# A change to a kernel

A Trainium2 kernel in Tile. Each change is traced through the code before it is run; then its result is given, and at the end why.

## The inputs

From the reference program:

~~~python
D_MODEL = 1024
BATCH = 1
SEQ = 512
DEPTH = 1
DEC_BATCH = 8
DEC_SEQ = 8
PAST_LEN = 4096
PAGE_SIZE = 128
CHUNK = 128
GM_WIDTH = D_MODEL
GM_GROUPS = 8
GM_GROUP_DIM = GM_WIDTH // GM_GROUPS
RET_HEADS = 8
RET_DK = D_MODEL // RET_HEADS
RET_DV = 2 * RET_DK
RET_QK = RET_HEADS * RET_DK
RET_V = RET_HEADS * RET_DV
D_FF = 2816
N_MOD = 9
EPS = 1e-6
ROPE_BASE = 10000.0
IN_SIZES = (GM_WIDTH, GM_WIDTH, RET_QK, RET_QK, RET_V, RET_V, D_MODEL, D_MODEL)
IN_COLS = sum(IN_SIZES)
SPLIT_POINTS = tuple(int(s) for s in np.cumsum(IN_SIZES)[:-1])
kernel_name = "hybrid_gmlp_retention_macaron_adaln_step"
_drawn_inputs = setup_inputs
def setup_inputs(seed: int = 0) -> dict:
    key = jax.random.key(seed)
    ks = jax.random.split(key, 32)
    f32 = jnp.float32
    def nrm(k, shape, scale):
        return jax.random.normal(k, shape, f32) * scale
    def gain(k, shape):
        return 1.0 + 0.02 * jax.random.normal(k, shape, f32)
    return {
        "x_prompt": nrm(ks[0], (BATCH, SEQ, D_MODEL), 1.0),
        "x_sample": nrm(ks[1], (DEC_BATCH, DEC_SEQ, D_MODEL), 1.0),
        "state_ret": nrm(ks[2], (DEPTH, DEC_BATCH, RET_HEADS, RET_DK, RET_DV), 0.5),
        "c_prompt": nrm(ks[3], (BATCH, D_MODEL), 1.0),
        "c_sample": nrm(ks[4], (DEC_BATCH, D_MODEL), 1.0),
        "w_ada": nrm(ks[5], (DEPTH, D_MODEL, N_MOD * D_MODEL), 0.5 * D_MODEL ** -0.5),
        "b_ada": nrm(ks[6], (DEPTH, N_MOD * D_MODEL), 0.01),
        "n1_g": gain(ks[7], (DEPTH, D_MODEL)),
        "w1_gate": nrm(ks[8], (DEPTH, D_MODEL, D_FF), D_MODEL ** -0.5),
        "w1_up": nrm(ks[9], (DEPTH, D_MODEL, D_FF), D_MODEL ** -0.5),
        "w1_down": nrm(ks[10], (DEPTH, D_FF, D_MODEL), D_FF ** -0.5),
        "nm_g": gain(ks[11], (DEPTH, D_MODEL)),
        "w_in": nrm(ks[12], (DEPTH, D_MODEL, IN_COLS), D_MODEL ** -0.5),
        "gm_ln_g": gain(ks[13], (DEPTH, GM_WIDTH)),
        "gm_ln_b": nrm(ks[14], (DEPTH, GM_WIDTH), 0.01),
        "gm_ws": nrm(ks[15], (DEPTH, GM_GROUPS, CHUNK, CHUNK), CHUNK ** -0.5),
        "gm_bs": gain(ks[16], (DEPTH, GM_GROUPS, CHUNK)),
        "w_a": nrm(ks[17], (DEPTH, GM_WIDTH, D_MODEL), GM_WIDTH ** -0.5),
        "w_b": nrm(ks[18], (DEPTH, RET_V, D_MODEL), RET_V ** -0.5),
        "w_o": nrm(ks[19], (DEPTH, D_MODEL, D_MODEL), D_MODEL ** -0.5),
        "n2_g": gain(ks[20], (DEPTH, D_MODEL)),
        "w2_gate": nrm(ks[21], (DEPTH, D_MODEL, D_FF), D_MODEL ** -0.5),
        "w2_up": nrm(ks[22], (DEPTH, D_MODEL, D_FF), D_MODEL ** -0.5),
        "w2_down": nrm(ks[23], (DEPTH, D_FF, D_MODEL), D_FF ** -0.5),
        "final_g": gain(ks[24], (D_MODEL,)),
    }
def setup_inputs(seed=0):
    import zlib
    import numpy as np
    out = dict(_drawn_inputs(seed))
    spreads = {}
    factors = {'n1_g': 8.0,
     'gm_ln_g': 20.668,
     'gm_ln_b': 43.274,
     'gm_bs': 172.276,
     'n2_g': 23.904,
     'final_g': 23.395,
     'w_b': 3.228}
    for name, (base, spread) in spreads.items():
        noise = np.random.default_rng([zlib.crc32(name.encode()), seed]).standard_normal(out[name].shape)
        drawn = base * np.exp(spread * noise) if base else spread * noise
        out[name] = __import__('jax').numpy.asarray(drawn.astype(out[name].dtype))
    for name, factor in factors.items():
        out[name] = (out[name] * factor).astype(out[name].dtype)
    return out
~~~

## The kernel

This version passes the check below. Parts that the changes do not touch are left out, as marked.

~~~python
from contextlib import ExitStack
import concourse.bass as bass
import concourse.tile as tile
from concourse import bass_utils, mybir
from concourse.masks import make_identity
from concourse._compat import with_exitstack
F32 = mybir.dt.float32
F32R = mybir.dt.float32r
AF = mybir.ActivationFunctionType
ALU = mybir.AluOpType
PSUM = bass.MemoryType.PSUM
DRAM = bass.MemoryType.DRAM
P = 128
D = 1024
KC = D // P
NP = 512
NB = 8
LS = 8
NS = NB * LS
T = NP + NS
# ... lines 21 to 23 left out
HEADS = 8
DV = 256
# ... lines 26 to 33 left out
HALF = (slice(0, H), slice(H, T))
# ... lines 35 to 73 left out
def layer_kernel(ctx: ExitStack, tc: tile.TileContext, a):
    nc = tc.nc
    PE, DVE, ACT, POOL = nc.tensor, nc.vector, nc.scalar, nc.gpsimd
# ... lines 77 to 83 left out
    def nm(s):
        count[0] += 1
        return f"{s}_{count[0]}"
# ... lines 87 to 92 left out
    def slot(shape, dt=F32):
        turn[1] += 1
        if now["slu"] and turn[1] % (NSLOT + NSLOT2) < NSLOT2:
            return now["slu"].tile(shape, dt, tag="c", name=nm("c"), bufs=NSLOT2)
        return now["sl"].tile(shape, dt, tag="c", name=nm("c"), bufs=now["slots"])
# ... lines 98 to 102 left out
        return pp.tile([P, 512], F32, tag="ps", name=nm("ps"), bufs=8)
# ... lines 104 to 122 left out
    def split_w(raw, eng=None):
        hi, lo = high_low(list(raw.shape[1:]))
        ACT.copy(out=hi, in_=raw)
        (eng or DVE).tensor_tensor(out=lo, in0=raw, in1=hi.bitcast(F32), op=ALU.subtract)
        return hi, lo
    def load_w(src, k0, kc, c0, cols, eng=None):
        return split_w(load_raw(src, k0, kc, c0, cols), eng)
    def split(hi, lo, src):
        ACT.copy(out=hi, in_=src)
        DVE.tensor_tensor(out=lo, in0=src, in1=hi.bitcast(F32), op=ALU.subtract)
    def run(order, steps):
        traced = nc.cur_bb.bb.instructions
        first = traced[-1]
        for s in order.split():
            steps.pop(s)()
# ... lines 138 to 157 left out
    def start(gen, delay=0.0):
        side.append([gen, delay])
        return gen
    def tick(us):
        for s in list(side):
            s[1] -= us
            while s in side and s[1] <= 0:
                try:
                    s[1] += next(s[0])
                except StopIteration:
                    side.remove(s)
    def finish(*gens):
        for s in list(side):
            if not gens or s[0] in gens:
                for _ in s[0]:
# ... lines 173 to 186 left out
    def ada_tile(shape=(P, 2, 512)):
        return adas.tile(list(shape), F32, tag="ada", name=nm("ada"), bufs=2)
# ... lines 189 to 194 left out
    POOL.memset(ones, 1.0)
    onesr = cst.tile([P, P], F32R, name="onesr")
    POOL.tensor_copy(out=onesr, in_=ones)
    epsT = cst.tile([P, 1], F32, name="epsT")
    POOL.memset(epsT, EPS)
# ... lines 200 to 202 left out
    POOL.memset(cs, 0.0)
    xtok = {}
    ss = cst.tile([P, 2, NT], F32, name="ss")
    POOL.memset(ss, 1.0)
    for i in range(2):
        for n in range(NT):
            rows = P if n < 4 else NS
            t = first.tile([rows, 512], F32, name=nm("xt"))
# ... lines 211 to 217 left out
    DVE.tensor_copy(out=cs[:, :, 0:9], in_=psc[:, 0:72].rearrange("p (k c) -> p k c", c=9))
# ... lines 219 to 223 left out
    def ada_copy(ps):
        M = now["M"]()
        ACT.copy(out=M, in_=ps)
# ... lines 227 to 238 left out
        DVE.tensor_tensor(out=dst, in0=t if len(dst.shape) == 3 else t.rearrange("p (m j) c -> p m j c", m=2),
                          in1=bias, op=ALU.add)
    def ada_end(ps, dst, bias):
        M = ada_copy(ps)
        yield 4.0
        ada_add(ada_turn(M), dst, bias)
    def ada_strip(s, pause=0.0):
        ps = bank()
        for kk in range(2):
            ws = [now["ada"]() for _ in range(2)]
            for i, w in enumerate(ws):
                k0 = 4 * kk + 2 * i
# ... lines 251 to 254 left out
            yield pause
            for g in range(4):
                ada_mm(ps, 4 * kk + g, ws[g // 2][:, g % 2, :])
        yield from ada_end(
            ps, mT[:, 4 * s:4 * s + 4, :], vec[:, 4 * s:4 * s + 4].unsqueeze(2).broadcast_to([P, 4, 9])
        )
        yield pause
    class First:
        def __init__(self, p):
            self.p, self.ws = p, []
            for k in range(KC):
# ... lines 266 to 273 left out
                self.ws.append(w)
        def mm(self):
            self.ps = bank()
            for k in range(KC):
                ada_mm(self.ps, k, self.ws[k])
        def copy(self):
            self.M = ada_copy(self.ps)
# ... lines 281 to 292 left out
    def ada_rest(strips, pause):
        for s in strips:
            yield from ada_strip(s, pause)
# ... lines 296 to 305 left out
        DVE.tensor_scalar(out=t, in0=mT[:, idx * 8:(idx + 1) * 8, :], scalar1=f, scalar2=None, op0=ALU.mult)
        return t
    def bl(ap):
        return ap.rearrange("p (b l) -> p b l", l=LS)
    def bc(ap):
        return ap.unsqueeze(2).broadcast_to([P, NB, LS])
    class Norm:
        def __init__(self, eng=POOL):
            self.eng, self.all = eng, None
            self.n, self.t, self.ps, self.r, self.u = [0, 0], ([], []), {}, {}, {}
        def square(self, x, h):
# ... lines 317 to 321 left out
            self.t[h].append(t)
            ACT.activation(out=t, in_=x[:, HALF[h]], func=AF.Square)
        def sum(self, h):
            t = self.t[h].pop(0)
# ... lines 326 to 341 left out
        def q(self, i, h):
# ... lines 343 to 346 left out
            elif i == 1:
# ... lines 348 to 351 left out
    def resid(x, ps, c, h, g):
# ... lines 353 to 357 left out
        if h == 1:
            u = tp.tile([P, NS], F32, tag="s", name=nm("s"), bufs=3)
            DVE.tensor_tensor(out=bl(u), in0=bl(ps[:, w:H]), in1=bc(g[:, c, 1:9]), op=ALU.mult)
            return lambda: POOL.tensor_tensor(out=x[:, NP:T], in0=x[:, NP:T], in1=u, op=ALU.add)
# ... lines 362 to 365 left out
    def proj(w, X, h, kc=KC, c0=0, ks=None, ps=None):
        ps = bank() if ps is None else ps
        wh, wl = w
        for k in ks or range(kc):
            xh, xl = X[k]
            for z, (s, m) in enumerate(((wh, xh), (wh, xl), (wl, xh))):
# ... lines 372 to 384 left out
    def memo(f):
        kept = []
        def get():
            if not kept:
                kept.append(f())
# ... lines 390 to 397 left out
    class Operands:
# ... lines 399 to 401 left out
        def x(self, p, r, cl):
            n = cl.stop - cl.start
            DVE.tensor_tensor(
                out=self.hb[:, 2 * p:2 * p + 2, cl], in0=x2(p)[:, :, cl],
                in1=r.unsqueeze(1).broadcast_to([P, 2, n]), op=ALU.mult,
            )
        def b(self, c, cl):
            t = self.hb[:, c, cl]
# ... lines 410 to 412 left out
        def s(self, p):
            c0, c1 = 2 * p, 2 * p + 2
            u4 = self.hb[:, c0:c1, NP:T].rearrange("p c (b l) -> p c b l", l=LS)
            s0 = self.sh * 8
            for m, op in ((self.g[:, c0:c1, 1:9], ALU.mult), (mT[:, s0 + c0:s0 + c1, 1:9], ALU.add)):
                DVE.tensor_tensor(out=u4, in0=u4, in1=m.unsqueeze(3).broadcast_to([P, 2, NB, LS]), op=op)
        def blocks(self, j):
            hb = self.hb
            return tuple(hb[:, c:c + 2, cl] for c in (2 * j, 4 + 2 * j) for cl in HALF)
# ... lines 422 to 426 left out
        def hi(self, name, j):
# ... lines 428 to 430 left out
            else:
                ACT.copy(out=hi, in_=src)
# ... lines 433 to 471 left out
    def norm_steps(st, n, O, h):
# ... lines 473 to 476 left out
        for p in range(4):
            st[f"x{p}{h}"] = lambda p=p: O.x(p, n.r[h], HALF[h])
            for c in range(2):
                if h:
                    st[f"b{p}{c}"] = lambda p=p, c=c: O.b(2 * p + c, slice(H, NP))
# ... lines 482 to 502 left out
    def prod(ps, w, x, fresh):
        (wh, wl), (xh, xl) = w, x
        for j in range(4):
            for z, (s, m) in enumerate(((wh, xh), (wh, xl), (wl, xh))):
# ... lines 507 to 510 left out
        tick(cost(4))
    def snap(ps, t=None):
        if t is None:
            t = now["sn"].tile([P, H], F32, tag="sn", name=nm("sn"), bufs=3)
        ACT.copy(out=t, in_=ps[:, :H])
        return t
    class Weights:
        def put_hi(self, names, src, neg=False):
# ... lines 519 to 521 left out
            else:
                ACT.copy(out=hl[:, 0], in_=src)
            self.hl[names] = hl, src, neg
        def put_lo(self, names):
# ... lines 526 to 532 left out
            for i, m in enumerate(names):
# ... lines 534 to 539 left out
        def finish_hi(self):
            self.G = slot([P, T], F32R), slot([P, T], F32R)
            ACT.copy(out=self.G[0], in_=self.g)
# ... lines 543 to 546 left out
    class Plain(Weights):
        def __init__(self, cols, n):
            self.cols, self.n, self.g, self.w, self.hl, self.raw = cols, n, None, {}, {}, []
            for z in range(2):
# ... lines 551 to 553 left out
                self.raw.append(t.rearrange("p m k c -> p m (k c)"))
# ... lines 555 to 562 left out
        def h0a(self):
            self.A = [bank() for _ in range(2)]
            for ps, w in zip(self.A, ("n11", "n21")):
                prod(ps, self.w[w], op("N11"), True)
        def snaps(self):
            self.s = [snap(ps, half() if self.n and i else None) for i, ps in enumerate(self.A)]
        def h1a(self):
            self.D = [bank() for _ in range(2)]
# ... lines 571 to 595 left out
    class Pair(Weights):
        def __init__(self, cols):
            self.cols, self.w, self.hl = cols, {}, {}
            self.p, self.q = (raw4([2, 4, P]) for _ in range(2))
# ... lines 600 to 704 left out
    def behind():
        while held:
            held.pop(0)()
    def stream(p, begun=False):
# ... lines 709 to 722 left out
        held.append(p.p4)
    class Down:
# ... lines 725 to 730 left out
        def hi(self, c):
            self.load(c)
            hl = self.home(c, [P, 2, self.n, P])
            ACT.copy(out=hl[:, 0], in_=self.raw[c])
# ... lines 735 to 747 left out
    def ffn(xs, wg, wu, wd, gate, p, home, last_down):
        ends = [sum(GROUPS[:i + 1]) for i in range(len(GROUPS))]
        G = [p[0].G, p[1].G]
        for i in range(2, FC + 1):
# ... lines 752 to 765 left out
            if i > 2:
                p[i - 1].p4()
                G.append(p[i - 1].G)
# ... lines 769 to 782 left out
            elif i in ends:
                for c, h in PLAIN:
                    resid_all(xs[c], proj(W[c], G, h, kc=n), c, h, gate())
                    tick(cost(n))
# ... lines 787 to 797 left out
    parts.append(First(2))
    pairs[1] = Plain(cols(w1, 1), 1)
    parts.append(First(3))
    pairs[2] = Pair(cols(w1, 2))
    junk = ada_tile()
    for i in range(2):
        for n in range(NT):
            m = P if n < 4 else NS
# ... lines 806 to 810 left out
    def turn_x(c):
# ... lines 812 to 816 left out
        PE.transpose(
            psS[:, c * NS:(c + 1) * NS], in_=xtok[4, c // 4][:, (c % 4) * P:(c % 4 + 1) * P],
            identity=ident[0:NS, 0:NS],
# ... lines 820 to 823 left out
    def diagonals():
        for n in range(NT):
            m = P if n < 4 else NS
            dg.append(half(w=P))
# ... lines 828 to 830 left out
    def rows():
        psR.extend(bank() for _ in range(2))
        for n in range(NT):
            m = P if n < 4 else NS
# ... lines 835 to 837 left out
    def rows_out():
        ACT.copy(out=rowr[:, 0:NP], in_=psR[0])
        ACT.copy(out=rowr[:, NP:T], in_=psR[1][:, 0:NS])
# ... lines 841 to 861 left out
    steps["dg"], steps["rw"], steps["rr"] = diagonals, rows, rows_out
    steps["xS"] = lambda: DVE.tensor_copy(
        out=xall[:, :, NP:T], in_=psS[:, 0:KC * NS].rearrange("p (c t) -> p c t", c=KC))
    for p in range(4):
        steps[f"mm{p}"], steps[f"M{p}"], steps[f"tr{p}"], steps[f"m{p}"] = (
            parts[p].mm, parts[p].copy, parts[p].turn, parts[p].add)
        steps[f"xr{p}"] = lambda p=p: O1().x(p, rowr, slice(0, T))
        for c in range(2):
            steps[f"b{p}{c}"] = lambda p=p, c=c: O1().b(2 * p + c, slice(0, NP))
# ... lines 871 to 881 left out
    win = a["w_in"][0]
    U0, V0, Q0, K0, RV0, RG0, GA0, GB0 = 0, 1024, 2048, 3072, 4096, 6144, 8192, 9216
    def two(c0, c1=None):
        return (win, c0), (win, c0 + P if c1 is None else c1)
# ... lines 886 to 894 left out
    class Kept:
        def __init__(self, func=None, dst=None):
            self.func, self.dst, self.t, self.left = func, dst, {}, [2, 2]
        def __getitem__(self, i):
            if i not in self.t:
                stream_slots()
                self.t[i] = slot([P, T])
# ... lines 902 to 904 left out
        def post(self, i, h, src):
            if self.func:
                ACT.activation(out=self.out(i, h), in_=src, func=self.func)
            elif src.tensor is not self[i].tensor:
                ACT.copy(out=self.out(i, h), in_=src)
            self.left[i] -= 1
            if not self.left[i]:
                POOL.dma_start(out=self.dst(i), in_=self[i])
    qkd = dr.tile([P, 2 * HEADS, T], F32, name="qkd")
    rgd = dr.tile([P, 2 * HEADS, T], F32, name="rgd")
# ... lines 915 to 918 left out
    def qk(hd):
        return two(Q0 + hd * P, K0 + hd * P), Kept(None, lambda i: qkd[:, 2 * hd + i])
    def rg(hd):
        return two(RG0 + hd * DV), Kept(AF.Silu, lambda i: rgd[:, 2 * hd + i])
# ... lines 923 to 928 left out
    def last_down1(W, product):
        finish(rest)
        gate, g, ps, rest_of = gate1m(), a2(), {}, {}
# ... lines 932 to 945 left out
        for n in ("Gh0", "Gl0", "Gh1", "Gl1"):
            ends.pop(n)
# ... lines 948 to 959 left out
        for h in range(2):
            norm_steps(steps, n2, O, h)
            def q2(h=h):
                n2.q(2, h)
                POOL.dma_start(out=rowd[:, HALF[h]], in_=n2.r[h])
# ... lines 965 to 970 left out
    xx = pool(xxreg, "xx", "right")
    XT = [xx.tile([P, 2, 2, T], F32R, tag="x", name=nm("xx"), bufs=4) for _ in range(KC // 2)]
    X.extend((XT[c // 2][:, 0, c % 2], XT[c // 2][:, 1, c % 2]) for c in range(KC))
    def operands_of_values():
        g = a2()
        row = slot([P, T])
        POOL.dma_start(out=row, in_=rowd)
        come = []
        for c in range(KC + 1):
            if c < KC:
                come.append(slot([P, T]))
                POOL.dma_start(out=come[c], in_=x1d[:, c])
            yield 6.0
            if c == 0:
                yield 14.0
                continue
            c, t = c - 1, come[c - 1]
            DVE.tensor_tensor(out=t, in0=t, in1=row, op=ALU.mult)
            yield 2.0
            ACT.activation(
                out=t[:, 0:NP], in_=t[:, 0:NP], func=AF.Identity, scale=g[:, c, 0:1], bias=mT[:, 24 + c, 0:1]
            )
            for m, op in ((g[:, c, 1:9], ALU.mult), (mT[:, 24 + c, 1:9], ALU.add)):
                DVE.tensor_tensor(out=bl(t[:, NP:T]), in0=bl(t[:, NP:T]), in1=bc(m), op=op)
            yield 4.0
            ACT.copy(out=X[c][0], in_=t)
            yield 4.0
            DVE.tensor_tensor(out=X[c][1], in0=t, in1=X[c][0].bitcast(F32), op=ALU.subtract)
            yield 6.0
    start(operands_of_values(), 4.0)
    start(ada_rest(range(10, 18), 8.0), 9.0)
    for w in (
        [qk(hd) for hd in range(1, HEADS)] + [rg(hd) for hd in range(2, HEADS)]
        + [gb(c) for c in range(0, KC, 2)] + [ga(c) for c in range(0, KC, 2)]
    ):
        stream(pair2(w))
    finish()
    accd = dr.tile([P, KC, T], F32, name="accd")
    lg = [1.0 - 2.0 ** (-5 - i) for i in range(HEADS)]
    rts, tks = [], {}
    def mix_pools():
        behind()
        ffn1.close()
        places.close()
        now["wraw"] = None
        now["sl"], now["slots"] = pool(tok_pools, "slt"), NSLOT
        rt = pool(st, "rt", "right")
        rope, qdS = rt.tile([P, 2, T], F32, name="rope"), rt.tile([P, 2, 160], F32, name="qdS")
        nc.sync.dma_start(out=rope, in_=a["rope"])
        POOL.memset(qdS, 0.0)
        selI = rt.tile([P, 2, NS], F32, name="selI")
        nc.sync.dma_start(out=selI, in_=a["selI"])
        rts.extend((rt, selI))
        tks["rope"], tks["qdS"] = rope, qdS
        for n, shape in (("stats", [P, NT, 2, 6]), ("mv", [P, NT, 2]), ("var", [P, NT]), ("rs", [P, NT]), ("t5", [P, NT])):
            tks[n] = rt.tile(shape, F32, name=n)
        POOL.memset(tks["mv"], 1.0)
        tks["hs"] = hs = rt.tile([P, KC, P], F32R, name="hs")
        for i in range(KC // 2):
            for z in range(2):
                POOL.tensor_copy(
                    out=hs[:, 2 * i:2 * i + 2, z * NS:(z + 1) * NS], in_=XT[i][:, z, :, NP:T].bitcast(F32)
                )
    def fetch(hd):
        t = [slot([P, T]) for _ in range(4)]
        for i in range(4):
            nc.sync.dma_start(out=t[i], in_=qkd[:, 2 * hd + i] if i < 2 else rgd[:, 2 * hd + i - 2])
        return t
    def rotary(x):
        rope, y = tks["rope"], slot([P, T])
        DVE.tensor_tensor(out=y[0:64], in0=x[64:128], in1=rope[64:128, 1], op=ALU.mult)
# ... lines 1042 to 1055 stand in the diff
        rv = []
        for n in range(4):
            ps = bank()
            i = 0
            for kk in range(KC):
                wh, wl = (w[:, kk % 4, :] for w in wv[kk // 4])
                xh, xl = (x[:, n * P:(n + 1) * P] for x in X[kk])
                for s, m in ((xh, wh), (xl, wh), (xh, wl)):
                    PE.matmul(ps[:, :DV], lhsT=s, rhs=m, start=i == 0, stop=i == 23)
                    i += 1
            if n % 2 == 0:
                rv.append(slot([P, 2, DV]))
            ACT.copy(out=rv[n // 2][:, n % 2, :], in_=ps[:, :DV])
            tick(24 * 0.109)
        rvs = rts[0].tile([P, DV], F32, tag="rvs", name=nm("rvs"), bufs=2)
        ps = bank()
        i = 0
        for kk in range(KC):
            for w in wv[kk // 4]:
                PE.matmul(ps[:, :DV], lhsT=tks["hs"][:, kk, :], rhs=w[:, kk % 4, :], start=i == 0, stop=i == 15)
                i += 1
        sw = half()
        ACT.copy(out=sw[0:NS, :DV], in_=ps[NS:P, :DV])
        ACT.copy(out=sw[NS:P, :DV], in_=ps[0:NS, :DV])
        DVE.tensor_tensor(out=rvs, in0=ps[:, :DV], in1=sw[:, :DV], op=ALU.add)
        tick(16 * 0.109)
        return rv, rvs
    def core(hd, q, k, rg, rv, rvs, OB):
        rt, selI = rts
        qdS = tks["qdS"]
        hc, S0 = tks["states"]
        ps = bank()
        for n in range(4):
            cl = slice(n * P, (n + 1) * P)
            PE.matmul(ps[:, cl], lhsT=k[:, cl], rhs=q[:, cl], start=True, stop=True)
        sc = slot([P, 4, P])
        DVE.tensor_tensor(
            out=sc, in0=ps.rearrange("p (n t) -> p n t", n=4),
            in1=hc[:, 0:P].unsqueeze(1).broadcast_to([P, 4, P]), op=ALU.mult,
        )
        ps = bank()
        PE.matmul(ps[0:NS, 0:NS], lhsT=k[:, NP:T], rhs=q[:, NP:T], start=True, stop=True)
        scs = rt.tile([NS, NS], F32, tag="scs", name=nm("scs"), bufs=2)
        DVE.tensor_tensor(out=scs, in0=ps[0:NS, 0:NS], in1=hc[0:NS, P:P + NS], op=ALU.mult)
        qd = slot([P, T])
        POOL.tensor_tensor(
            out=qd[:, 0:NP].rearrange("p (n t) -> p n t", n=4), in0=q[:, 0:NP].rearrange("p (n t) -> p n t", n=4),
            in1=hc[:, 192:320].unsqueeze(1).broadcast_to([P, 4, P]), op=ALU.mult,
        )
        POOL.tensor_tensor(
            out=qdS.rearrange("p g (b x) -> p g b x", x=40)[:, :, :, 0:LS],
            in0=q[:, NP:T].rearrange("p (g b l) -> p g b l", g=2, l=LS),
            in1=hc[:, 320:328].unsqueeze(1).unsqueeze(1).broadcast_to([P, 2, 4, LS]), op=ALU.mult,
        )
        ps = bank()
        for n in range(4):
            cl = slice(n * P, (n + 1) * P)
            PE.transpose(ps[:, cl], in_=k[:, cl], identity=ident)
        kd = slot([P, 4, P])
        ACT.activation(out=kd.rearrange("p n d -> p (n d)"), in_=ps, func=AF.Copy, scale=hc[:, 328:329])
        k2 = half(w=2 * P).rearrange("p (g z t) -> p g z t", g=2, z=4)
        POOL.tensor_copy(
            out=k2[:, :, 0:2], in_=k[:, NP:T].rearrange("p (z t) -> p z t", z=2).unsqueeze(1).broadcast_to([P, 2, 2, 32])
        )
        POOL.tensor_copy(
            out=k2[:, :, 2:4], in_=k[:, NP:T].rearrange("p (g t) -> p g t", g=2).unsqueeze(2).broadcast_to([P, 2, 2, 32])
        )
        ps = bank()
        for g in range(2):
            PE.transpose(ps[:, g * P:(g + 1) * P], in_=k2[:, g].rearrange("p z t -> p (z t)"), identity=ident)
        kx = half(F32R, 2 * P)
        ACT.activation(out=kx, in_=ps[:, 0:2 * P], func=AF.Copy, scale=hc[:, 329:330])
        vx = slot([P, 2, DV], F32R)
        ACT.copy(out=vx, in_=rvs.unsqueeze(1).broadcast_to([P, 2, DV]))
        for g in range(2):
            zk, zv = slice(64 + 32 * g, 96 + 32 * g), slice(96 - 32 * g, 128 - 32 * g)
            c = kx[zk, g * P:(g + 1) * P]
            DVE.scalar_tensor_tensor(
                out=c, in0=ps[zk, g * P:(g + 1) * P], scalar=hc[zk, 329:330], in1=c.bitcast(F32),
                op0=ALU.mult, op1=ALU.subtract,
            )
            DVE.tensor_tensor(out=vx[zv, g], in0=rvs[zk], in1=vx[zk, g].bitcast(F32), op=ALU.subtract)
        km = [slot([P, 4, P], F32R) for _ in range(2)]
        for g in range(2):
            POOL.tensor_tensor(
                out=km[g], in0=kx[:, g * P:(g + 1) * P].bitcast(F32).unsqueeze(1).broadcast_to([P, 4, P]),
                in1=hc[:, 330 + 4 * g:334 + 4 * g].unsqueeze(2).broadcast_to([P, 4, P]), op=ALU.mult,
            )
        yield 4.0
        S = []
        for n in range(4):
            ps = bank()
            PE.matmul(ps[:, :DV], lhsT=kd[:, n, :], rhs=rv[n // 2][:, n % 2, :], start=True, stop=True)
# ... lines 1149 to 1151 left out
            else:
                DVE.scalar_tensor_tensor(
                    out=t, in0=S[-1], scalar=lg[hd] ** P, in1=ps[:, :DV], op0=ALU.mult, op1=ALU.add
                )
            S.append(t)
        POOL.dma_start(out=a["ret_state_prompt"][0, 0, hd], in_=S[3])
        yield 4.0
# ... lines 1159 to 1162 left out
                PE.matmul(
                    pi[32 * z:32 * z + 32, 0:P], lhsT=qdS[:, g, 32 * bb:32 * bb + 32],
                    rhs=S0[2 * g + bb // 2][:, bb % 2, e * P:(e + 1) * P], start=bb == 0, stop=bb == 3,
                    tile_position=(0, 32 * z),
                )
        oi = half(w=P)
        ACT.copy(out=oi, in_=pi[:, 0:P])
        yield 2.0
        o = [slot([P, T]) for _ in range(2)]
        sq = [slot([P, T]) for _ in range(2)]
        for e in range(2):
            ps = bank()
            ins = [PE.matmul(ps[:, 0:NS], lhsT=rvs[0:NS, e * P:(e + 1) * P], rhs=scs, start=True, stop=False,
                             skip_group_check=True)]
            ins.append(PE.matmul(ps[:, 0:NS], lhsT=oi, rhs=selI[:, e, :], start=False, stop=True, skip_group_check=True))
            in_order(ins)
            ACT.copy(out=o[e][:, NP:T], in_=ps[:, 0:NS])
            ps = bank()
            ins = []
            for n in range(4):
                cl = slice(n * P, (n + 1) * P)
                ins.append(PE.matmul(
                    ps[:, cl], lhsT=rv[n // 2][:, n % 2, e * P:(e + 1) * P], rhs=sc[:, n, :],
                    start=n == 0, stop=n == 0, skip_group_check=True,
                ))
            for n in range(1, 4):
                cl = slice(n * P, (n + 1) * P)
                ins.append(PE.matmul(
                    ps[:, cl], lhsT=S[n - 1][:, e * P:(e + 1) * P], rhs=qd[:, cl],
                    start=False, stop=True, skip_group_check=True,
                ))
            in_order(ins)
            ACT.copy(out=o[e][:, 0:NP], in_=ps)
            ACT.activation(out=sq[e], in_=o[e], func=AF.Square)
            yield 2.0
        DVE.tensor_tensor(out=sq[0], in0=sq[0], in1=sq[1], op=ALU.add)
        sqr = [slot([P, T], F32R) for _ in range(2)]
        split(sqr[0], sqr[1], sq[0])
        yield 4.0
        for _ in range(2):
            OB.append((slot([P, T], F32R), slot([P, T], F32R)))
        ps = [bank() for _ in range(2)]
        for h in range(2):
            for e in range(2):
                PE.matmul(ps[h][:, :H], lhsT=onesr, rhs=sqr[e][:, HALF[h]], start=e == 0, stop=e == 1)
        r = tp.tile([P, T], F32, tag="all", name=nm("r"), bufs=1)
        u = slot([P, T])
        for h in range(2):
            ACT.activation(
                out=r[:, HALF[h]], in_=ps[h][:, :H], func=AF.Abs_reciprocal_sqrt, scale=1.0 / DV, bias=epsT
            )
        for j in range(4):
            p2 = bank()
            for i in range(2):
                PE.matmul(
                    p2[:, i * DV:(i + 1) * DV], lhsT=km[j // 2][:, j % 2 * 2 + i, :], rhs=vx[:, j // 2], start=True, stop=True
                )
            s2 = S0[j].rearrange("p b e -> p (b e)")
            DVE.scalar_tensor_tensor(out=s2, in0=s2, scalar=lg[hd] ** LS, in1=p2, op0=ALU.mult, op1=ALU.add)
            POOL.dma_start(
                out=a["ret_state_sample"][0, 2 * j:2 * j + 2, hd].rearrange("b d e -> d b e"), in_=S0[j]
            )
        yield 2.0
        DVE.scalar_tensor_tensor(out=u, in0=r, scalar=-0.5 / DV, in1=r, op0=ALU.mult, op1=ALU.mult)
        for h in range(2):
            DVE.scalar_tensor_tensor(
                out=u[:, HALF[h]], in0=ps[h][:, :H], scalar=DV * EPS, in1=u[:, HALF[h]], op0=ALU.add, op1=ALU.mult
            )
        DVE.scalar_tensor_tensor(out=r, in0=u, scalar=1.5, in1=r, op0=ALU.add, op1=ALU.mult)
        for e in range(2):
# ... lines 1233 to 1240 stand in the diff
        n = 8 // kc
        wb = load_w(a["w_b"][0], 2 * hds[0], kc, j * n * P, n * P)
        OB = [x for hd in hds for x in OBs[hd]]
        for c in range(n):
            t = slot([P, T])
            for h in range(2):
                ps = proj(wb, OB, h, kc=kc, c0=c * P)
                ACT.copy(out=t[:, HALF[h]], in_=ps[:, :H])
                tick(cost(kc))
            dst = accd[:, n * j + c, :]
            if hds[0] == 0:
                POOL.dma_start(out=dst, in_=t)
            else:
                POOL.dma_start(out=dst, in_=t, accum_op=ALU.add)
    v = {}
    vd = dr.tile([P, 2, NT, 512], F32, name="vd")
# ... lines 1257 to 1289 stand in the diff
            m = P if n < 4 else NS
            DVE.bn_aggr(out=mv[0:m, n, :], in_=tks["stats"][0:m, n])
        DVE.tensor_scalar(out=var, in0=mv[:, :, 1], scalar1=EPS, scalar2=None, op0=ALU.add)
        DVE.tensor_scalar(
            out=t5.bitcast(I32), in0=var.bitcast(I32), scalar1=1, scalar2=None, op0=ALU.logical_shift_right
        )
        DVE.tensor_scalar(
            out=rs.bitcast(I32), in0=t5.bitcast(I32), scalar1=-1.0, scalar2=float(0x5F3759DF),
            op0=ALU.mult, op1=ALU.add,
        )
        for _ in range(4):
            yield 1.5
            DVE.scalar_tensor_tensor(out=t5, in0=rs, scalar=-0.5, in1=rs, op0=ALU.mult, op1=ALU.mult)
            DVE.tensor_tensor(out=t5, in0=t5, in1=var, op=ALU.mult)
            DVE.scalar_tensor_tensor(out=rs, in0=t5, scalar=1.5, in1=rs, op0=ALU.add, op1=ALU.mult)
        for i in range(2):
            lng, lnb = slot([P, 512]), slot([P, 512])
            cl = slice(i * 512, (i + 1) * 512)
            nc.sync.dma_start(out=lng, in_=a["gm_ln_g"][0, cl].partition_broadcast(P))
            nc.sync.dma_start(out=lnb, in_=a["gm_ln_b"][0, cl].partition_broadcast(P))
            yield 4.0
            for n in range(NT):
                m = P if n < 4 else NS
                t = v[n, i]
                DVE.scalar_tensor_tensor(
                    out=t, in0=t, scalar=mv[0:m, n, 0:1], in1=lng[0:m], op0=ALU.subtract, op1=ALU.mult
                )
                DVE.scalar_tensor_tensor(
                    out=t, in0=t, scalar=rs[0:m, n:n + 1], in1=lnb[0:m], op0=ALU.mult, op1=ALU.add
                )
                POOL.dma_start(out=vd[0:m, i, n], in_=t)
                if n == 4:
                    POOL.dma_start(out=vout[:, cl], in_=t)
                yield 2.5
    def gate_u(g):
        wu = load_w(win, 0, KC, U0 + g * P, P)
        t = slot([P, T])
        for h in range(2):
            ps = proj(wu, X, h)
            ACT.activation(out=t[:, HALF[h]], in_=ps[:, :H], func=AF.Gelu_apprx_tanh)
# ... lines 1330 to 1378 stand in the diff
        for g in range(4 * i, 4 * i + 4):
            DVE.tensor_tensor(
                out=wd8[:, g, :].rearrange("p (b l) -> p b l", l=LS),
# ... lines 1382 to 1387 stand in the diff
    def mix(g):
        gs = slice(g % 4 * P, (g % 4 + 1) * P)
        w, b = wm[g // 4][:, g % 4], bs[g // 4][:, g % 4]
        ps = bank()
        for n in range(4):
            PE.matmul(ps[:, n * P:(n + 1) * P], lhsT=v[n, g // 4][:, gs], rhs=w, start=True, stop=True)
        p2 = bank()
        PE.matmul(p2[:, 0:NS], lhsT=v[4, g // 4][:, gs], rhs=wd8[:, g, :], start=True, stop=True)
        t = slot([P, T])
        DVE.tensor_tensor(
            out=t[:, 0:NP].rearrange("p (n t) -> p n t", n=4), in0=ps.rearrange("p (n t) -> p n t", n=4),
            in1=b.unsqueeze(1).broadcast_to([P, 4, P]), op=ALU.add,
        )
        DVE.tensor_tensor(
# ... lines 1402 to 1416 stand in the diff
            fetch_u(g + 2)
        tick(2.0)
        if g == 3:
            finish(prev)
            st.close()
            now["slu"] = pool(tok_pools, "slu")
        if g in (5, 6):
            out_b((HEADS - 1,), g - 5)
    sa, acc = [], []
    def gates_of(c):
        t = [slot([P, T]) for _ in range(3)]
        for d, src in zip(t, (gad, gbd, accd)):
            nc.sync.dma_start(out=d, in_=src[:, c])
        POOL.tensor_tensor(out=t[2], in0=t[2], in1=t[1], op=ALU.mult)
        sa.append(t[0])
        acc.append(t[2])
    gates_of(0)
    gates_of(1)
    now["xa"] = xx
    XT = [nine("xa", [P, 2, 2, T]) for _ in range(KC // 2)]
    X = [(XT[k // 2][:, 0, k % 2], XT[k // 2][:, 1, k % 2]) for k in range(KC)]
    xt2 = []
    def home_o(c, shape):
        if c < 2:
            return whl(shape[1:])
        if c < 5:
            return nine("xs1", shape)
        return home_wd(c, shape) if c < 7 else hb_pool.tile(shape, F32R, tag="wo", name=nm("wo"), bufs=1)
    Wo = Down(a["w_o"][0], 0, KC, home_o)
    late = []
    def merge(c, h):
        t = sa[c][:, HALF[h]]
        DVE.tensor_tensor(out=t, in0=t, in1=acc[c][:, HALF[h]], op=ALU.add)
        split(X[c][0][:, HALF[h]], X[c][1][:, HALF[h]], t)
    for pr in ([0], [1], [2], [3], [4], [5], [6, 7]):
        W = {c: load_w(a["w_a"][0], 0, KC, c * P, P) for c in pr}
        if len(pr) == 2:
            Wo[0]
            Wo[1]
        for h in range(2):
            for c in pr:
                ps = proj(W[c], OA, h)
                t = sa[c][:, HALF[h]]
                DVE.tensor_tensor(out=t, in0=ps[:, :H], in1=t, op=ALU.mult)
                if len(pr) == 2:
                    merge(c, h)
                tick(cost(KC))
        if len(pr) == 1:
            late.append(pr[0])
        while len(late) > (2 if pr[0] < 4 else 0):
            c = late.pop(0)
            for h in range(2):
                merge(c, h)
        for c in pr:
            if c + 2 < KC:
                gates_of(c + 2)
    def x2(p):
        return xt2[p]
    finish()
    now["slu"] = None
    tok_pools.close()
    ffn2, st = ExitStack(), ExitStack()
    hreg, greg = ExitStack(), ExitStack()
    xp = pool(st, "xp2", "right")
    for p in range(KC // 2):
        xt2.append(xp.tile([P, 2, T], F32, tag="x", name=nm("x2"), bufs=4))
        nc.sync.dma_start(out=xt2[p], in_=x1d[:, 2 * p:2 * p + 2, :])
    xs = [xt2[c // 2][:, c % 2] for c in range(KC)]
    now["xs1"], now["sn"], now["whs"] = pool(ffn2, "xs1"), pool(ffn2, "sn"), pool(ffn2, "whs")
    now["wraw"] = pool(ffn2, "raw")
# ... lines 1487 to 1519 left out
    def tok_part(n, cs):
        m = P if n < 4 else NS
# ... lines 1522 to 1527 left out
    def tok_end(n):
        m = P if n < 4 else NS
        cl = slice(n * P, n * P + m)
        ps = bank()
        PE.matmul(ps[0:m, 0:2], lhsT=n4.all[:, cl], rhs=ones[:, 0:2], start=True, stop=True)
# ... lines 1533 to 1535 left out
        DVE.scalar_tensor_tensor(out=t, in0=r, scalar=-0.5 / D, in1=r, op0=ALU.mult, op1=ALU.mult)
        DVE.scalar_tensor_tensor(out=t, in0=ps[0:m, 0:1], scalar=D * EPS, in1=t, op0=ALU.add, op1=ALU.mult)
        DVE.scalar_tensor_tensor(out=r, in0=t, scalar=1.5, in1=r, op0=ALU.add, op1=ALU.mult)
        dst = a["y_prompt"][0, cl] if n < 4 else a["y_sample"].rearrange("b l d -> (b l) d")
# ... lines 1540 to 1547 left out
    def early_tokens():
        for n in range(2):
            tok_part(n, range(KC))
            tok_end(n)
            yield 0.0
# ... lines 1553 to 1561 left out
    def last_down2(W, product):
        warm(AF.Abs_reciprocal_sqrt)
        ahead = {(0, 0): 2, (0, 1): 3, (1, 0): 6, (1, 1): 7, (2, 1): 4, (3, 1): 5}
        for c, h in LAST:
# ... lines 1566 to 1569 left out
            tick(cost(W.n))
# ... lines 1571 to 1581 left out
_OUTS = [
    ("y_prompt", (1, NP, D)),
    ("y_sample", (NB, LS, D)),
    ("ret_state_prompt", (1, 1, HEADS, P, DV)),
    ("ret_state_sample", (1, NB, HEADS, P, DV)),
    ("gmlp_v_sample", (1, NB, LS, D)),
]
_PLAIN = ["x_prompt", "x_sample", "state_ret", "w_ada", "w1_gate", "w1_up", "w1_down",
          "w_in", "gm_ln_g", "gm_ln_b", "gm_bs", "w_a", "w_b", "w_o", "w2_gate", "w2_up", "w2_down"]
def shape_constants():
# ... lines 1592 to 1594 left out
    pos = np.concatenate([np.arange(NP), np.tile(4096 + np.arange(LS), NB)]).astype(f32)
# ... lines 1596 to 1599 left out
    hconst = np.zeros((HEADS, P, 338), f32)
    i = np.arange(P)
    j = np.arange(NS)
    scale = P ** -0.5
    for h in range(HEADS):
        g = 1.0 - 2.0 ** (-5 - h)
        d = i[None, :] - i[:, None]
        hconst[h, :, 0:P] = np.where(d >= 0, g ** np.maximum(d, 0), 0.0) * scale
        d = j[None, :] - j[:, None]
        same = (j[None, :] // LS) == (j[:, None] // LS)
        hconst[h, 0:NS, P:P + NS] = np.where((d >= 0) & same, g ** np.maximum(d, 0), 0.0) * scale
        hconst[h, :, 192:320] = (g ** (i + 1.0))[None, :]
        hconst[h, :, 320:328] = (g ** (np.arange(LS) + 1.0))[None, :]
        hconst[h, :, 328] = g ** (P - 1.0 - i) * scale
        hconst[h, :, 329] = g ** (LS - 1.0 - i % LS) * scale
        for b in range(NB):
            z = np.array([1, 0, 1, 1] if b < 4 else [0, 1, 1, 1])[i // 32]
            hconst[h, :, 330 + b] = z * ((i % 32) // LS == b % 4)
    gmc = np.zeros((P, P + NS), f32)
    gmc[:, 0:P] = i[None, :] >= i[:, None]
    gmc[0:NS, P:] = same & (j[None, :] >= j[:, None])
    selI = np.zeros((P, 2, NS), f32)
    for r in range(P):
        selI[r, (r // 32) % 2, 32 * (r // 64) + r % 32] = 1.0
    return {"selI": selI, "rope": rope, "hconst": hconst, "gmc": gmc}
def arrays_of(inputs):
# ... lines 1626 to 1629 left out
    arrays["gm_wsT"] = np.ascontiguousarray(np.asarray(inputs["gm_ws"])[0].transpose(2, 0, 1))
# ... lines 1631 to 1633 left out
def kernel(**inputs):
# ... lines 1635 to 1648 left out
    return tuple(r.results[0][f"out_{name}_dram"] for name, _ in _OUTS)
~~~

## The check

Each version is built for the chip and then run in the instruction-level simulator with its race detector on. The run must end, and the outputs must be finite and agree with the reference within bounds. A version can fail by a data race, a semaphore race, a deadlock, NaN or inf, wrong values, a read of memory that it has not written, or a refusal by the build. The simulator fills memory that was never written with NaN and refuses most reads of bytes that still belong to an earlier tile. Tile gives a tile its slot at its first write; tiles of one tag take their slots in the order in which the code first writes them, while other ready work may be reordered; a deadlock over slots is found when the kernel is built.

## Change 1, to the kernel above

~~~diff
--- before.py
+++ after.py
@@ -1042,14 +1042,14 @@
         DVE.tensor_tensor(out=y[64:128], in0=x[0:64], in1=rope[0:64, 1], op=ALU.mult)
         DVE.tensor_tensor(out=x, in0=x, in1=rope[:, 0], op=ALU.mult)
         POOL.tensor_tensor(out=x, in0=x, in1=y, op=ALU.add)
-    def states(hd, queue):
+    def states(hd):
         rt = rts[0]
         hc = rt.tile([P, 338], F32, tag="hc", name=nm("hc"), bufs=2)
-        queue.dma_start(out=hc, in_=a["hconst"][hd])
+        nc.sync.dma_start(out=hc, in_=a["hconst"][hd])
         S0 = []
         for j in range(4):
             t = rt.tile([P, 2, DV], F32, tag="S0", name=nm("S0"), bufs=4)
-            queue.dma_start(out=t, in_=a["state_ret"][0, 2 * j:2 * j + 2, hd].rearrange("b d e -> d b e"))
+            nc.sync.dma_start(out=t, in_=a["state_ret"][0, 2 * j:2 * j + 2, hd].rearrange("b d e -> d b e"))
             S0.append(t)
         tks["states"] = hc, S0
     def values_of(hd, wv):
@@ -1233,8 +1233,6 @@
             POOL.tensor_tensor(out=o[e], in0=o[e], in1=rg[e], op=ALU.mult)
             DVE.tensor_tensor(out=o[e], in0=o[e], in1=r, op=ALU.mult)
             split(OB[e][0], OB[e][1], o[e])
-        if hd + 1 < HEADS:
-            states(hd + 1, nc.scalar)
         yield 0.0
     def out_b(hds, j):
         kc = 2 * len(hds)
@@ -1257,33 +1255,36 @@
     ud = dr.tile([P, KC, T], F32, name="ud")
     vout = a["gmlp_v_sample"][0].rearrange("b l d -> (b l) d")
     I32 = mybir.dt.int32
-    def values(i):
-        ws = [load_w(win, 2 * kk, 2, V0 + i * 512, 512) for kk in range(4)]
+    def values(i, z):
+        ws = [load_w(win, 4 * kk, 4, V0 + i * 512 + z * 256, 256) for kk in range(2)]
+        cl = slice(z * 256, (z + 1) * 256)
         for n in range(NT):
             ps = bank()
             for kx in range(KC):
-                w = ws[kx // 2]
+                w = ws[kx // 4]
                 if n < 4:
                     xh, xl = (x[:, n * P:(n + 1) * P] for x in X[kx])
                     terms = ((xh, w[0]), (xl, w[0]), (xh, w[1]))
                 else:
                     terms = ((tks["hs"][:, kx, :], w[0]), (tks["hs"][:, kx, :], w[1]))
-                for z, (s, m) in enumerate(terms):
+                for y, (s, m) in enumerate(terms):
                     PE.matmul(
-                        ps, lhsT=s, rhs=m[:, kx % 2, :], start=kx == 0 and z == 0,
-                        stop=kx == KC - 1 and z == len(terms) - 1,
+                        ps[:, :256], lhsT=s, rhs=m[:, kx % 4, :], start=kx == 0 and y == 0,
+                        stop=kx == KC - 1 and y == len(terms) - 1,
                     )
             m = P if n < 4 else NS
-            t = slot([m, 512])
+            if z == 0:
+                v[n, i] = slot([m, 512])
+            t = v[n, i][:, cl]
             if n < 4:
-                ACT.activation(out=t, in_=ps, func=AF.Gelu_apprx_tanh)
+                ACT.activation(out=t, in_=ps[:, :256], func=AF.Gelu_apprx_tanh)
             else:
-                ACT.copy(out=t, in_=ps[NS:P])
-                DVE.tensor_tensor(out=t, in0=ps[0:NS], in1=t, op=ALU.add)
+                ACT.copy(out=t, in_=ps[NS:P, :256])
+                DVE.tensor_tensor(out=t, in0=ps[0:NS, :256], in1=t, op=ALU.add)
                 ACT.activation(out=t, in_=t, func=AF.Gelu_apprx_tanh)
-            v[n, i] = t
-            DVE.bn_stats(out=tks["stats"][0:m, n, i, :], in_=t)
-            tick(24 * 0.216)
+            if z:
+                DVE.bn_stats(out=tks["stats"][0:m, n, i, :], in_=v[n, i])
+            tick((24 if n < 4 else 16) * 0.109)
     def layer_norm():
         mv, var, rs, t5 = (tks[n] for n in ("mv", "var", "rs", "t5"))
         for n in range(NT):
@@ -1330,49 +1331,61 @@
             tick(cost(KC))
         POOL.dma_start(out=ud[:, g], in_=t)
     mix_pools()
-    states(0, nc.sync)
-    coming, prev, OBs = fetch(0), None, []
+    states(0)
+    rows, prev, OBs = {0: fetch(0)}, None, []
+    def beside(hd):
+        if hd < 2:
+            yield lambda: values(hd, 0)
+            yield lambda: values(hd, 1)
+        elif hd % 2 == 0:
+            for j in range(4):
+                yield lambda j=j: out_b((hd - 2, hd - 1), j)
+        elif hd < HEADS - 1:
+            for g in range(2 * hd - 6, 2 * hd - 2):
+                yield lambda g=g: gate_u(g)
     for hd in range(HEADS):
-        mine = coming
         wv = [load_w(win, 4 * i, 4, RV0 + hd * DV, DV) for i in range(2)]
-        coming = hd + 1 < HEADS and fetch(hd + 1)
         if hd:
-            for x in mine[:2]:
-                rotary(x)
+            states(hd)
         rv, rvs = values_of(hd, wv)
         if hd == 0:
-            for x in mine[:2]:
+            for x in rows[0][:2]:
                 rotary(x)
-        else:
+        OBs.append([])
+        q, k, *gates = rows.pop(hd)
+        prev = core(hd, q, k, gates, rv, rvs, OBs[hd])
+        start(prev, 0.5)
+        if hd == 2:
+            start(layer_norm(), 1.0)
+        work = list(beside(hd))
+        for i, f in enumerate(work):
+            f()
+            if i == 0 and hd + 1 < HEADS:
+                rows[hd + 1] = fetch(hd + 1)
+            if i == len(work) - 2 and i:
+                for x in rows[hd + 1][:2]:
+                    rotary(x)
+        if len(work) == 2:
+            for x in rows[hd + 1][:2]:
+                rotary(x)
+        if hd + 1 < HEADS:
             finish(prev)
-        OBs.append([])
-        prev = core(hd, mine[0], mine[1], mine[2:], rv, rvs, OBs[hd])
-        start(prev, 0.5)
-        if hd < 2:
-            values(hd)
-            if hd:
-                start(layer_norm(), 1.0)
-        elif hd % 2 == 0:
-            for j in range(4):
-                out_b((hd - 2, hd - 1), j)
-        elif hd < 6:
-            for g in range(2 * hd - 6, 2 * hd - 2):
-                gate_u(g)
+        if hd == HEADS - 2:
+            gmc = slot([P, P + NS])
+            nc.sync.dma_start(out=gmc, in_=a["gmc"])
+            wm, bs = ([slot([P, 4, P]) for _ in range(2)] for _ in range(2))
+            ws8, wd8 = slot([NS, 8, LS]), slot([NS, 8, NS])
+            for b in range(NB):
+                nc.sync.dma_start(out=ws8[b * LS:(b + 1) * LS], in_=a["gm_wsT"][0:LS, :, 0:LS])
+            for i in range(2):
+                nc.sync.dma_start(out=wm[i], in_=a["gm_wsT"][:, 4 * i:4 * i + 4])
+                nc.sync.dma_start(out=bs[i], in_=a["gm_bs"][0, 4 * i:4 * i + 4].partition_broadcast(P))
     VT = [xx.tile([P, 4, T], F32, tag="x", name=nm("v"), bufs=4) for _ in range(3)]
     for i in range(2):
         for n in range(NT):
             m, z = P if n < 4 else NS, NT * i + n
             v[n, i] = VT[z // 4][0:m, z % 4, 0:512]
             nc.sync.dma_start(out=v[n, i], in_=vd[0:m, i, n])
-    gmc = slot([P, P + NS])
-    nc.sync.dma_start(out=gmc, in_=a["gmc"])
-    wm, bs = ([slot([P, 4, P]) for _ in range(2)] for _ in range(2))
-    ws8, wd8 = slot([NS, 8, LS]), slot([NS, 8, NS])
-    for b in range(NB):
-        nc.sync.dma_start(out=ws8[b * LS:(b + 1) * LS], in_=a["gm_wsT"][0:LS, :, 0:LS])
-    for i in range(2):
-        nc.sync.dma_start(out=wm[i], in_=a["gm_wsT"][:, 4 * i:4 * i + 4])
-        nc.sync.dma_start(out=bs[i], in_=a["gm_bs"][0, 4 * i:4 * i + 4].partition_broadcast(P))
     us, OA = {}, []
     def masks(i):
         DVE.tensor_tensor(out=wm[i], in0=wm[i], in1=gmc[:, 0:P].unsqueeze(1).broadcast_to([P, 4, P]), op=ALU.mult)
@@ -1382,6 +1395,8 @@
                 in0=ws8[:, g, :].unsqueeze(1).broadcast_to([NS, NB, LS]),
                 in1=gmc[0:NS, P:P + NS].rearrange("p (b l) -> p b l", l=LS), op=ALU.mult,
             )
+    masks(0)
+    masks(1)
     def fetch_u(g):
         us[g] = slot([P, T])
         nc.sync.dma_start(out=us[g], in_=ud[:, g])
@@ -1402,15 +1417,13 @@
             out=bl(t[:, NP:T]), in0=bl(p2[:, 0:NS]),
             in1=b[:, 0:LS].unsqueeze(1).broadcast_to([P, NB, LS]), op=ALU.add,
         )
-        POOL.tensor_tensor(out=t, in0=t, in1=us[g], op=ALU.mult)
+        (POOL if g % 2 else DVE).tensor_tensor(out=t, in0=t, in1=us[g], op=ALU.mult)
         OA.append((slot([P, T], F32R), slot([P, T], F32R)))
         split(OA[-1][0], OA[-1][1], t)
     fetch_u(0)
     fetch_u(1)
     out_b((HEADS - 2,), 0)
-    masks(0)
     out_b((HEADS - 2,), 1)
-    masks(1)
     for g in range(8):
         mix(g)
         if g + 2 < 8:
~~~

### Trace

1. The hunks in order.
 - `states(hd)`: loses its queue argument; `hc` (tag `hc`, 2 bufs) and four `S0` (tag `S0`, 4 bufs) load on the sync queue.
 - `core`: the tail call `states(hd + 1, nc.scalar)` is removed.
 - `values(i, z)`: works on 256-column halves, touching weights [P,4,256], `ps[:, :256]`, `v[n, i]` (tag `c`) and `stats`.
 - Head loop: `rows` dict, `beside`, `fetch` and `rotary` moved, `finish(prev)` at the end of each head, `layer_norm` started at head 2.
 - Constants `gmc`, `wm`, `bs`, `ws8`, `wd8` (tag `c`) are taken at head 6; both `masks` calls run directly after the VT loads.
 - `mix`: even groups multiply by `us[g]` on DVE.

2. `states`. Who sets `tks["states"]` before each core reads it? `states(0)` precedes the loop, and `if hd: states(hd)` precedes `values_of`. Core hd is a generator, so `hc, S0 = tks["states"]` executes at its first advance, for heads 0 to 6 in a tick of head hd's work or in `finish(prev)`. Both come before `states(hd + 1)`. For head 7 there is no later call. The contents are right for every head.

3. S0 slots. `states(1)` first-writes four S0 tiles, whose slots belong to head 0. The last accesses of those are the `scalar_tensor_tensor` on `s2` and the POOL DMA out, both traced before `finish(prev)` ends head 0. For their S0 slots these loads wait only on earlier-traced work, so no cycle appears there. The core makes no read of S0 after those DMAs.

4. `values` weights. `load_w(win, 4 * kk, 4, V0 + i*512 + z*256, 256)`, kk=0,1: K tiles 0-3 and 4-7. In the loop kx=0 takes ws[0] row 0, kx=3 ws[0] row 3, kx=4 ws[1] row 0, kx=7 ws[1] row 3. This is correct. The tile shape equals that of `wv` (`4 * i, 4, ..., DV` with DV=256), and 4x256 equals the former 2x512 elements; two pairs are live where four were.

5. `values` name clash: the inner loop formerly reused `z`. It now runs on `y`, with `start=kx == 0 and y == 0`, so the outer `z` survives to `if z == 0`. The stop falls on the last term of kx=7, for three terms or two. One group per bank, [128,256] fp32 = 1 KiB, inside a 2 KiB bank.

6. Half writes of `v`. For z=0 the slot is made and columns 0-255 written; z=1 writes 256-511 of the same `v[n, i]`. Is any half read unwritten? `bn_stats` runs only `if z`, on all 512 columns. `layer_norm` reads `v` after head 1. For n=4, m=64: ACT copies `ps[NS:P, :256]` to partitions 0-63, DVE adds `ps[0:NS, :256]` with one PSUM input, ACT applies the gelu. Both halves get all three. This holds for i=0 and i=1.

7. `beside` by head.
 - hd=0,1: two `values` calls, bound to the parameter `hd`.
 - hd=2: four `out_b((0,1), j)`; hd=4: (2,3); hd=6: (4,5).
 - hd=3: gate_u 0..3; hd=5: 4..7.
 - hd=7: `hd < HEADS - 1` is false, so empty.
 All eight `ud` groups and all head pairs match the old loop. `out_b` at hd=2 needs OBs[0] and OBs[1], both filled because `finish(prev)` closed core 1.

8. Is each q and k rotated exactly once? Head 0: after `values_of`. For hd=0, len=2: `i == 0 and i` is false, and the following `if len(work) == 2` rotates rows[1], fetched at i=0. For hd=2, len=4: fetch(3) at i=0, rotary at i=2. For hd=6: fetch(7), rotary at i=2. For hd=7 nothing is fetched, and `rows.pop(7)` found its entry. Once each.

9. Names. `rows` was a function earlier, but `steps["rw"]` bound the object when assigned, and no printed closure calls `rows` afterwards. `q, k, *gates` gives two gates from four tiles. `q` and `k` become locals of the kernel; no printed closure relies on outer ones.

10. `layer_norm` timing. It starts at hd=2 with delay 1.0, after all of `v` and `stats` exist. Its yields sum to 6 + 2*(4 + 12.5) = 39. Head 2's `out_b` calls and then head 3's `values_of` and `gate_u` tick. `cost` is left out, but `values_of` alone ticks 4*2.616 + 1.744 = 12.2 per head, so heads 3 to 7 give 61. It therefore finishes before `v[n, i]` is rebound to VT, and the vd writes are traced before the vd loads.

11. Slot pressure, tag `c`. `NSLOT` is left out, so only the change in demand can be set down. Could a core tile wait for OB0, whose last reader is `out_b` with a `t` slot later in tag order? That would be a build deadlock if the pool were short. At core 2's middle the new code holds `v` 10, OB0/OB1 8, later gates 2, rows[3] 4, rv 2, plus about 13 core tiles, near 39. The old code held rows[3] too, from before `values_of(2)`, plus `lng`/`lnb`, with `layer_norm` some 12 us further along, so about four `v` tiles fewer. The net growth is a few slots. Core 1 is now wholly finished first. During head 1 the new order has all ten `v` tiles by the first half, some of them earlier than before, with rows[2] fetched somewhat later. This is the one place not closed by a printed line.

12. Constants at head 6. Six of the seven slots are written there (`wd8` only in `masks`). In the old code core 7 was started and then these tiles were written before it advanced, so core 7 already ran beside them. By then `v` has left its slots. The added span is `values_of(7)`, with OB6 4 and rows[7] 4 live, well under the head-2 demand.

13. `masks`. `gmc`, `wm[i]` and `ws8` are written by sync DMAs traced earlier, all 64 partitions of `ws8` by eight DMAs of 8 rows. `masks(0)` and `masks(1)` fill `wd8` groups 0-3 and 4-7 before `mix(0)` reads them. Correct.

14. `mix` multiply on DVE: `t` and `us[g]` are both SBUF [P,T] F32, a legal operand pair starting at partition 0. Tile orders it against the adds before and the split after.

15. VT: three tiles on tag `x` reuse X slots; the last X readers are `values_of(7)` and the gate work, all traced before. `hs` is a separate tile.

16. Weighing. Data flow, indices, PSUM groups and engine rules close. The riskiest new access is `bn_stats` over the half-written `v[n, i]`, closed by `if z:`. The remaining doubt is a deadlock over tag `c` around heads 1 and 2, where demand rises by a few slots against an unseen `NSLOT`. The forecast is a pass, with a deadlock as the leading alternative.

Verdict before the run: it passes the check (chance of passing: 73 in 100).

### Result

The version passed the check. It also gave the right result on a Trainium2 chip.

## Why change 1 passed

A near version produced NaN or inf:

~~~text
NonfiniteError: ud_8310 has 73728 nan elements, 100%
~~~

From that version to this one:

~~~diff
--- before.py
+++ after.py
@@ -1340,8 +1340,8 @@
         elif hd % 2 == 0:
             for j in range(4):
-                yield lambda: out_b((hd - 2, hd - 1), j)
+                yield lambda j=j: out_b((hd - 2, hd - 1), j)
         elif hd < HEADS - 1:
             for g in range(2 * hd - 6, 2 * hd - 2):
-                yield lambda: gate_u(g)
+                yield lambda g=g: gate_u(g)
     for hd in range(HEADS):
         wv = [load_w(win, 4 * i, 4, RV0 + hd * DV, DV) for i in range(2)]
~~~

The head loop's calls are now made late: `work = list(beside(hd))` runs the generator to its end before `f()` calls anything. A plain lambda would then look up `g` or `j` after its loop had finished. `yield lambda g=g: gate_u(g)` and `yield lambda j=j: out_b((hd - 2, hd - 1), j)` fix each value when the lambda is made. `hd` needs no such default, since it is a parameter that stays constant within each call.

The near version lacks those defaults. At head 3 it calls `gate_u(3)` four times and at head 5 `gate_u(7)` four times, so `ud[:, g]` is written only for 3 and 7. `fetch_u(0)` loads `ud[:, 0]`, which holds 128 x 576 = 73728 elements. That is the message's count, all NaN; the index 0 is likely, as the message does not print it. In the head loop `out_b` would likewise run with `j` = 3 only, so heads 0 to 5 never write chunks 0 to 5 of `accd`, and the later `out_b((HEADS - 2,), 0)` and `out_b((HEADS - 2,), 1)` would accumulate onto unwritten memory there; the message does not show this. The deciding rule is Python's late binding of closure variables, read from the code; that unwritten memory holds NaN is the simulator's rule.

The trace in hindsight. The forecast was right. Step 7 decided it: its lists "gate_u 0..3" and "4..7" are correct. It noted binding only for `hd`, however, and never tested `g=g` and `j=j` against `list(...)`, which is where the near version broke. Step 16 instead named `bn_stats` as the riskiest access; that check holds but is not the near fault. Recounted: 39 for `layer_norm`, 12.2 per `values_of`, 61 for five heads, and 73728 elements per `ud` group all agree. One detail of step 1 is false: `finish(prev)` does not end each head, since `if hd + 1 < HEADS:` skips it at head 7, whose core advances in the later ticks. Nothing in the forecast turned on it. Step 11 rested on the unseen `NSLOT` and on estimated slot counts; the pass settles that doubt, since no slot deadlock arose in the build.

To carry over. When direct loop calls become lambdas collected in a list and called later, check that every loop variable in them is bound at creation, and count which slices of the DRAM tile get written before they are loaded.
